# A change to a kernel

A Trainium2 kernel in raw Bass. Each change is traced through the code before it is run; then its result is given, and at the end why.

## The inputs

From the reference program:

~~~python
D_MODEL = 1024
BATCH = 1
SEQ = 512
DEPTH = 1
RMS_EPS = 1e-6
HG_HEADS = 4
HG_DK = 128
HG_DV = 128
HG_WIDTH = 512
HG_CHUNK = 64
RW_HEADS = 8
RW_HEAD = 64
RW_WIDTH = 512
RW_DECAY_LORA = 64
RW_AAA_LORA = 64
RW_GATE_LORA = 128
RW_GN_EPS = 64e-5
RW_COLS = 1792
IN_WIDTHS = (512, 512, 512, 512, 1792, 1024, 1024)
IN_COLS = 5888
PK_HEADS = 8
PK_DIM = 128
PK_HALF = 64
N_KEYS = 128
N_EXPERTS = 16384
PK_TOPK = 16
PEER_BLOCK = 128
PLE_DIM = 256
kernel_name = "hgrn2_rwkv7_peer_hybrid_block"
_drawn_inputs = setup_inputs
def setup_inputs(seed: int = 0) -> dict:
    key = jax.random.key(seed)
    ks = jax.random.split(key, 32)
    f32 = jnp.float32
    def nrm(k, shape, scale):
        return jax.random.normal(k, shape, f32) * scale
    def gain(k, shape):
        return 1.0 + 0.02 * jax.random.normal(k, shape, f32)
    return {
        "x": nrm(ks[0], (BATCH, SEQ, D_MODEL), 1.0),
        "p": nrm(ks[1], (DEPTH, BATCH, SEQ, PLE_DIM), 1.0),
        "norm_mix_w": gain(ks[2], (DEPTH, D_MODEL)),
        "w_in": nrm(ks[3], (DEPTH, D_MODEL, IN_COLS), D_MODEL ** -0.5),
        "hg_lb": nrm(ks[4], (DEPTH + 1, HG_WIDTH), 0.1),
        "hg_norm_w": gain(ks[5], (DEPTH, HG_WIDTH)),
        "rw_mu": jax.random.uniform(ks[6], (DEPTH, RW_COLS), f32),
        "rw_w0": jax.random.uniform(ks[7], (DEPTH, RW_WIDTH), f32, minval=-5.5, maxval=-0.5),
        "rw_w2": nrm(ks[8], (DEPTH, RW_DECAY_LORA, RW_WIDTH), 0.1),
        "rw_a0": nrm(ks[9], (DEPTH, RW_WIDTH), 0.1),
        "rw_a2": nrm(ks[10], (DEPTH, RW_AAA_LORA, RW_WIDTH), 0.1),
        "rw_g2": nrm(ks[11], (DEPTH, RW_GATE_LORA, RW_WIDTH), RW_GATE_LORA ** -0.5),
        "rw_k_k": 0.85 + nrm(ks[12], (DEPTH, RW_WIDTH), 0.02),
        "rw_k_a": gain(ks[13], (DEPTH, RW_WIDTH)),
        "rw_r_k": nrm(ks[14], (DEPTH, RW_WIDTH), 0.1),
        "rw_ln_w": gain(ks[15], (DEPTH, RW_WIDTH)),
        "rw_ln_b": nrm(ks[16], (DEPTH, RW_WIDTH), 0.02),
        "w_branch_hg": nrm(ks[17], (DEPTH, HG_WIDTH, D_MODEL), HG_WIDTH ** -0.5),
        "w_branch_rw": nrm(ks[18], (DEPTH, RW_WIDTH, D_MODEL), RW_WIDTH ** -0.5),
        "w_out": nrm(ks[19], (DEPTH, D_MODEL, D_MODEL), D_MODEL ** -0.5),
        "norm_ffn_w": gain(ks[20], (DEPTH, D_MODEL)),
        "peer_wq": nrm(ks[21], (DEPTH, D_MODEL, PK_HEADS * PK_DIM), D_MODEL ** -0.5),
        "peer_keys": nrm(ks[22], (DEPTH, 2, N_KEYS, PK_HALF), PK_HALF ** -0.5),
        "peer_u": nrm(ks[23], (DEPTH, N_EXPERTS, D_MODEL), D_MODEL ** -0.5),
        "peer_v": nrm(ks[24], (DEPTH, N_EXPERTS, D_MODEL), PK_HEADS ** -0.5),
        "norm_ple_w": gain(ks[25], (DEPTH, D_MODEL)),
        "ple_proj": nrm(ks[26], (DEPTH, PLE_DIM, D_MODEL), PLE_DIM ** -0.5),
        "ple_gate": nrm(ks[27], (DEPTH, D_MODEL, D_MODEL), D_MODEL ** -0.5),
        "final_norm_w": gain(ks[28], (D_MODEL,)),
    }
def setup_inputs(seed=0):
    import zlib
    import numpy as np
    out = dict(_drawn_inputs(seed))
    spreads = {}
    factors = {'hg_lb': 5.641,
     'hg_norm_w': 43.839,
     'rw_w2': 2.951,
     'rw_a0': 2.946,
     'rw_k_k': 126.347,
     'rw_k_a': 4.35,
     'rw_ln_w': 50.81,
     'rw_ln_b': 54.07,
     'norm_ple_w': 200.0,
     'final_norm_w': 20.478,
     'norm_ffn_w': 16.422}
    for name, (base, spread) in spreads.items():
        noise = np.random.default_rng([zlib.crc32(name.encode()), seed]).standard_normal(out[name].shape)
        drawn = base * np.exp(spread * noise) if base else spread * noise
        out[name] = __import__('jax').numpy.asarray(drawn.astype(out[name].dtype))
    for name, factor in factors.items():
        out[name] = (out[name] * factor).astype(out[name].dtype)
    return out
~~~

## The kernel

This version passes the check below. Parts that the changes do not touch are left out, as marked.

~~~python
from contextlib import ExitStack
import concourse.bass as bass
from concourse import mybir
F32 = mybir.dt.float32
I32 = mybir.dt.int32
U32 = mybir.dt.uint32
ALU = mybir.AluOpType
ACT = mybir.ActivationFunctionType
AX = mybir.AxisListType
P = 128
SEQ = 512
D = 1024
KD = D // P
NB = SEQ // P
EPS = 1e-6
GN_EPS = 64e-5
HG_HEADS = 4
RW_HEADS = 8
PAIRS = RW_HEADS // 2
RH = 64
LEVELS = [64, 32, 16, 8, 4, 2, 1]
STRIP = 256
RING = 3
PK_HEADS = 8
N_KEYS = 128
TOPK = 16
PLE = 256
CAND = [TOPK // (i + 1) for i in range(TOPK)]
N_CAND = sum(CAND)
EXP_HALF = 0.6065306597126334
# ... lines 31 to 36 stand in the diff
for _name, _n in [("norm_mix", 8), ("mu", 14), ("w0", 4), ("a0", 4), ("k_k", 4), ("k_a", 4), ("r_k", 4),
                  ("ln_w", 4), ("ln_b", 4), ("lb0", 4), ("lb1", 4), ("hg_norm", 4), ("norm_ple", 8)]:
    COLS[_name] = (_at, _n)
    _at += _n
N_COLS = _at
RW_STRIPS = [14, 10, 11, 8, 9, 12, 13]
FEATURE_STRIPS = RW_STRIPS + [0, 1, 2, 3, 6, 7]
TOKEN_STRIPS = [4, 5]
GATE_STRIPS = list(range(15, 23))
class Link:
    def __init__(self, eng, sem):
        self.eng, self.sem, self.n = eng, sem, 0
    def __call__(self, ins):
        ins.then_inc(self.sem, 1)
        self.n += 1
        self.eng.wait_ge(self.sem, self.n)
    def restart(self):
        self.eng.sem_clear(self.sem)
        self.n = 0
class Core:
    def __init__(self, nc, ctx):
        self.nc, self.phase_sems = nc, []
        self.const = ctx.enter_context(nc.sbuf_tensor("const", [P, 3072], F32))
        self.arena = ctx.enter_context(nc.sbuf_tensor("arena", [P, 97 * SLOT], F32))
        self.bank = [ctx.enter_context(nc.psum_tensor(f"bank{i}", [P, 512], F32)) for i in range(8)]
        at = 0
        def const(n):
            nonlocal at
            at += n
            return self.const[:, at - n:at]
        self.ident = const(P)
        self.ones_pair = const(P)
        self.ones_full = const(P)
        self.mask_t = const(len(LEVELS) * P).rearrange("p (l t) -> p l t", t=P)
        self.mask_n = const(len(LEVELS) * P).rearrange("p (l t) -> p l t", t=P)
        self.causal = const(2 * P).rearrange("p (a t) -> p a t", a=2)
        self.masks = self.const[:, 0:at]
        self.cols = const(N_COLS)
        self.lb = const(4)
        self.one_minus_lb = const(4)
        self.one_minus_ka = const(4)
        self.iota_cand = const(N_CAND)
        self.stats = const(64)
        self.zero_col = const(1)
    def sem(self, name):
        self.phase_sems.append(self.nc.alloc_semaphore(name=name))
        return self.phase_sems[-1]
    def end_phase(self):
# ... lines 85 to 99 left out
def make_constants(core, gp, made):
# ... lines 101 to 107 left out
    did(gp.affine_select(out=core.ident, in_=core.ident, pattern=[[-1, P]], compare_op=ALU.not_equal, fill=1.0,
# ... lines 109 to 119 left out
        for mask, half, lo in ((core.mask_t, 1, 0), (core.mask_n, 0, n_)):
# ... lines 121 to 126 left out
    did(gp.iota(core.iota_cand, pattern=[[1, N_CAND]], base=0, channel_multiplier=0,
                allow_small_or_imprecise_dtypes=True))
    assert n == N_CONSTANTS
def project(core, x, w_in_strips, params, w2, a2, g2):
    nc = core.nc
    m = mixer_inputs(core)
    bank = core.bank
# ... lines 134 to 186 left out
    with nc.Block() as block:
# ... lines 188 to 202 left out
        def _(pe):
# ... lines 204 to 206 left out
            for dk in range(KD):
                for b in range(NB):
                    if dk >= 2 and b == 0:
                        pe.wait_ge(h_ready, dk - 1)
                    ins = pe.transpose(bank[6 + dk % 2][:, b * P:(b + 1) * P], xs[:, b, dk * P:(dk + 1) * P], core.ident)
                ins.then_inc(turned, 1)
            pe.wait_ge(h_ready, KD)
            def strips(i, count):
                for s in range(count):
                    pe.wait_ge(strip_loaded[s], 16 * (i + 1))
                    for half in range(2):
                        tile = 2 * s + half
                        if not (isinstance(i, int) and i == 0):
# ... lines 220 to 256 left out
        def _(act):
# ... lines 258 to 264 left out
            for b in (0, 2):
                act.activation(xs[:, b, :], x_in[:, b, :], ACT.Copy, scale=rstd[:, b:b + 1]).then_inc(scaled_a, 1)
            act.wait_ge(loaded_p, 48)
            for dk in range(KD):
                act.wait_ge(turned, dk + 1)
                act.activation(m["h_t"][:, dk, :], bank[6 + dk % 2][:], ACT.Copy,
# ... lines 271 to 274 left out
            def take_rw(t):
# ... lines 276 to 278 left out
                act.activation(raw[t % 2][:, 1:SEQ + 1], bank[t % 6][:], ACT.Copy).then_inc(cols_taken, 1)
# ... lines 280 to 305 left out
            for j in range(12):
# ... lines 307 to 313 left out
                if not 4 <= j < 8:
                    dest = m["hq"][:, j, :] if j < 4 else m["hgo"][:, j - 8, :]
                    ins = act.activation(dest, bank[t % 6][:], ACT.Copy)
# ... lines 317 to 319 left out
            for t in range(n_feature, n_feature + 2 * NB):
                act.wait_ge(cols_ready, t + 1)
                s, b = divmod(t - n_feature, NB)
                act.activation(m["vh"][:, b, s * STRIP:(s + 1) * STRIP], bank[t % 6][:, 0:STRIP],
                               ACT.Copy).then_inc(cols_taken, 1)
        @block.vector
        def _(v):
# ... lines 327 to 337 left out
            v.tensor_scalar(mean, ssq, 1.0 / D, EPS, ALU.mult, ALU.add).then_inc(ms_ready, 1)
# ... lines 339 to 352 left out
            link(v.tensor_tensor(top, lb_t[:, 2, :], lb_t[:, 3, :], ALU.add))
            link(v.reciprocal(lb_t[:, 0, :], top))
            link(v.tensor_tensor(core.lb, lb_t[:, 2, :], lb_t[:, 0, :], ALU.mult))
            v.tensor_scalar(core.one_minus_lb, core.lb, -1.0, 1.0, ALU.mult, ALU.add)
            at, n = COLS["k_a"]
            link(v.tensor_scalar(core.one_minus_ka, core.cols[:, at:at + n], -1.0, 1.0, ALU.mult, ALU.add))
            def mix_shift(t):
# ... lines 360 to 362 left out
                v.scalar_tensor_tensor(out=dest, in0=diff[:, 0, :], scalar=core.col("mu", c),
                                       in1=raw[t % 2][:, 1:SEQ + 1], op0=ALU.mult, op1=ALU.add).then_inc(mixed, 1)
# ... lines 365 to 372 left out
            for j in range(PAIRS):
# ... lines 374 to 376 left out
                v.tensor_tensor_scan(m["cum"][:, j, :], chunk_ones, m["ld"][:, j, :], 0.0, ALU.mult, ALU.add)
            def finish_kk(j):
                a, k, kk = m["nb"][:, j, :], m["k"][:, j, :], m["kk"][:, j, :]
                v.wait_ge(lora_taken, 2 * j + 2)
                link(v.tensor_scalar(ka[:, 0, :], a, core.col("k_a", j), core.one_minus_ka[:, j:j + 1], ALU.mult, ALU.add))
# ... lines 382 to 391 left out
            for j in range(12):
# ... lines 393 to 399 left out
                elif j < 8:
                    h = j - 4
                    v.tensor_scalar(m["hcum"][:, h, :], sig[:, j % 2, :], core.one_minus_lb[:, h:h + 1],
                                    core.lb[:, h:h + 1], ALU.mult, ALU.add).then_inc(hg_used, 1)
                    v.wait_ge(hg_used, j + 1)
                    v.tensor_scalar(m["hk"][:, h, :], m["hcum"][:, h, :], -1.0, 1.0, ALU.mult,
                                    ALU.add).then_inc(f_ready, 1)
# ... lines 407 to 411 left out
            for h in range(HG_HEADS):
                ins = v.tensor_tensor_scan(m["hcum"][:, h, :], chunk_ones, ln_f[:, h, :], 0.0, ALU.mult, ALU.add)
            link(ins)
def mix(core):
    nc = core.nc
    m = mixer_inputs(core)
    bank = core.bank
# ... lines 419 to 461 left out
    with nc.Block() as block:
# ... lines 463 to 468 left out
        def _(act):
            act.wait_ge(first_state, 1)
            act.nop().then_inc(act_end, 1)
            with act.Fori(0, NB) as c:
# ... lines 473 to 476 left out
                act.activation(v_stage, m["v"][:, :, now], ACT.Copy).then_inc(s["staged"], 1)
                act.activation(v_h, m["vh"][:, bass.ds(c, 1), :], ACT.Copy)
                act.activation(k_stage, m["hk"][:, :, now], ACT.Copy).then_inc(s["staged"], 1)
# ... lines 480 to 488 left out
                act.activation(v_tok, heads_of(bank[6]), ACT.Copy).then_inc(s["tok_taken"], 1)
# ... lines 490 to 494 left out
                act.activation(k_tok, heads_of(bank[7]), ACT.Copy).then_inc(s["tok_taken"], 1)
                act.wait_ge(s["tok_ready"], after("tok_ready", c, 3))
                act.activation(b_tok, heads_of(bank[6]), ACT.Copy).then_inc(s["tok_taken"], 1)
                level_exp(2)
                act.wait_ge(s["tok_ready"], after("tok_ready", c, 4))
                act.activation(k_tok_h, heads_of(bank[7]), ACT.Copy).then_inc(s["tok_taken"], 1)
                for b in range(2):
                    act.wait_ge(s["x_first"], after("x_first", c, b + 1))
                    act.activation(x_n[:, 4 * b:4 * b + 4, :], heads_of(bank[head_bank["z"][b]]),
                                   ACT.Copy).then_inc(s["x_first_taken"], 1)
                for i in range(n_inv):
                    for b in range(2):
                        act.wait_ge(inv_y[b], c * n_inv + i + 1)
                        act.activation(y_sb[:, b], heads_of(bank[head_bank["y"][b]]),
                                       ACT.Copy).then_inc(inv_y_taken[b], 1)
# ... lines 510 to 512 left out
                for e in range(2):
                    ins = act.activation(rhs[:, 4 * e:4 * e + 4, :],
                                         bank[(2, 5)[e]][:, 0:PAIRS * RH].rearrange("p (j v) -> p j v", v=RH), ACT.Copy)
                ins.then_inc(s["rhs_taken"], 1)
                act.wait_ge(s["u_ready"], after("u_ready", c, 1))
                act.activation(u, bank[3][:].rearrange("p (h v) -> p h v", v=RH), ACT.Copy).then_inc(s["u_taken"], 1)
                act.wait_ge(s["hg_out"], after("hg_out", c, 1))
                act.activation(m["hq"][:, :, now], heads_of(bank[0]), ACT.Copy)
                act.wait_ge(s["out_ready"], after("out_ready", c, 1))
                act.activation(m["ld"][:, :, now], heads_of(bank[4]), ACT.Copy).then_inc(act_end, 1)
        @block.vector
        def _(v):
            link = Link(v, vector_link)
            v.wait_ge(first_state, 1)
            v.nop().then_inc(dve_end, 1)
            with v.Fori(0, NB) as c:
# ... lines 529 to 570 left out
                for j in range(PAIRS):
# ... lines 572 to 578 left out
                    if j == 0:
                        v.wait_ge(s["hg_scores"], after("hg_scores", c, 1))
                        v.tensor_tensor(att_t, heads_of(bank[0]), core.ident.unsqueeze(1).to_broadcast([P, HG_HEADS, P]),
                                        ALU.mult).then_inc(s["hg_att"], 1)
                    if j % 2 == 1:
# ... lines 584 to 587 left out
                        v.tensor_tensor(x_t[:, heads, :], x_t[:, heads, :],
                                        core.ident.unsqueeze(1).to_broadcast([P, 4, P]), ALU.add).then_inc(s["xt_first"], 1)
# ... lines 590 to 607 left out
                for h in range(HG_HEADS):
                    v.scalar_tensor_tensor(out=state_h[:, h, :], in0=state_h[:, h, :], scalar=e_inter[:, h, P - 1:P],
                                           in1=heads_of(bank[1])[:, h, :], op0=ALU.mult, op1=ALU.add)
                v.wait_ge(s["state_ready"], after("state_ready", c, 1))
                link(v.tensor_tensor(state, state_0, bank[6][:, 0:PAIRS * RH].rearrange("p (j v) -> p j v", v=RH), ALU.add))
# ... lines 613 to 615 left out
        def _(pe):
            pe.wait_ge(first_state, 1)
            pe.nop().then_inc(pe_end, 1)
            with pe.Fori(0, NB) as c:
# ... lines 620 to 623 left out
                def turn(src, to):
                    for j in range(4):
                        ins = pe.transpose(bank[to][:, j * P:(j + 1) * P], src[:, j, :], core.ident)
# ... lines 627 to 658 left out
                for b in range(2):
# ... lines 660 to 662 left out
                    for j in range(4):
                        ins = pe.transpose(bank[head_bank["z"][b]][:, j * P:(j + 1) * P], x_t[:, 4 * b + j, :], core.ident)
# ... lines 665 to 734 left out
                pe.nop().then_inc(pe_end, 1)
def finish(core, x, w_in_strips, g2, w_branch_hg, w_branch_rw, w_out, norm_ffn, wq):
    nc = core.nc
    m = mixer_inputs(core)
    bank = core.bank
# ... lines 740 to 748 left out
    x2 = core.slots(41, 8, D)[:, X2_AT[0], :]
# ... lines 750 to 787 left out
    with nc.Block() as block:
        @block.sync
        def _(sp):
# ... lines 791 to 804 left out
            sp.dma_start(x2, x[0:P, :]).then_inc(x_loaded, 16)
# ... lines 806 to 808 left out
        def _(pe):
# ... lines 810 to 853 left out
            for half in range(2):
                for k in range(4):
                    dk = 4 * half + k
                    ins = pe.transpose(bank[6 + half][:, k * P:(k + 1) * P], h_tok[:, dk * P:(dk + 1) * P], core.ident)
# ... lines 858 to 871 left out
        def _(act):
            act.wait_ge(g2_loaded, 16)
            act.nop().then_inc(gates_taken, 4)
            with act.Fori(0, PAIRS) as j:
                one = bass.ds(j, 1)
                act.wait_ge(y_done, j + 1)
                act.activation(g2_now, g2_all[:, bass.ds(j * P, P)], ACT.Copy).then_inc(g2_staged, 1)
# ... lines 879 to 893 left out
            act.activation(junk, x2, ACT.Square, accum_out=ssq).then_inc(squares, 1)
            act.wait_ge(ms_ready, 1)
            act.activation(root, mean, ACT.Sqrt).then_inc(x2_rooted, 1)
            for half in range(2):
                act.wait_ge(turned, half + 1)
                act.activation(h_t[:, 4 * half:4 * half + 4, :], bank[6 + half][:].rearrange("p (k t) -> p k t", t=P),
                               ACT.Copy).then_inc(turned_taken, 1)
            for h in range(PK_HEADS):
                act.wait_ge(q_ready, h + 1)
                act.activation(q_t[:, h, :], bank[h % 2][:, 0:P], ACT.Copy).then_inc(turned_taken, 1)
        @block.vector
        def _(v):
            link = Link(v, v_link)
            v.nop().then_inc(y_done, 1)
            with v.Fori(0, PAIRS) as j:
# ... lines 909 to 916 left out
                v.scalar_tensor_tensor(out=yc, in0=bank[4][:], scalar=-1.0 / RH, in1=y, op0=ALU.mult,
                                       op1=ALU.add).then_inc(centred, 1)
                v.wait_ge(o_sum, j + 1)
                v.tensor_scalar(o_root, bank[7][:], 1.0 / P, EPS, ALU.mult, ALU.add).then_inc(rooting, 1)
# ... lines 921 to 923 left out
                v.tensor_scalar(y_root, bank[4][:], 1.0 / RH, GN_EPS, ALU.mult, ALU.add).then_inc(rooting, 1)
# ... lines 925 to 927 left out
                link(v.tensor_scalar(out, yc, col("ln_w"), col("ln_b"), ALU.mult, ALU.add))
                link(v.tensor_tensor(out, out, rk, ALU.add))
# ... lines 930 to 937 left out
            for t in range(KD):
# ... lines 939 to 943 left out
                v.tensor_tensor(merged[:, t, :], gates_0[:, t, :], gates_0[:, KD + t, :], ALU.add).then_inc(merged_ready, 1)
            v.wait_ge(x_loaded, 16)
            for half in range(2):
                v.wait_ge(out_ready, half + 1)
                part = x2[:, half * 512:(half + 1) * 512]
                v.tensor_tensor(part, part, bank[4 + half][:], ALU.add).then_inc(x2_ready, 1)
            v.wait_ge(squares, 1)
            v.tensor_scalar(mean, ssq, 1.0 / D, EPS, ALU.mult, ALU.add).then_inc(ms_ready, 1)
# ... lines 952 to 954 left out
            v.scalar_tensor_tensor(out=h_tok, in0=x2, scalar=rstd, in1=norm_row, op0=ALU.mult,
                                   op1=ALU.mult).then_inc(h_ready, 1)
def experts(core, x, w_out, wq, keys_t, u_emb, v_emb, ple_gate, ple_proj, p_in, final_norm, out):
    nc = core.nc
    bank = core.bank
    m = mixer_inputs(core)
    turns = NB * PK_HEADS // 2
    per_block = PK_HEADS // 2
    picks = 2 * TOPK
    depth = 8
    diags = 4
    uses = picks // depth
    x2, h_tok, q_t = core.slots(41, 8, D), core.slots(33, 8, D), core.slots(49, 8)
    u_ring, v_ring = core.slots(0, 16, D), core.slots(57, 16, D)
# ... lines 969 to 972 left out
    diag = core.slots(31, 1, P)
    onehot = core.arena[:, 91 * SLOT:91 * SLOT + picks * N_CAND]
# ... lines 975 to 997 left out
        ap = core.arena[:, at:at + n]
        at += n
        if dt != F32:
            ap = ap.bitcast(dt)
        return ap if len(shape) == 1 else ap.rearrange("p (a b) -> p a b", b=shape[1])
    top, top_i, top_f = small(4, TOPK), small(4, TOPK, dt=U32), small(4, TOPK)
    cand, cand_id, cand_rest = small(2, N_CAND), small(2, N_CAND), small(2, N_CAND)
    best, best_i, best_f = small(2, TOPK), small(2, TOPK, dt=U32), small(2, TOPK)
    ids_f, shifted, weight = small(picks), small(2, TOPK), small(2, TOPK)
    total, inverse = small(2), small(2)
    gate_next, gate_now = small(2, TOPK), small(2, TOPK)
    ids = small(2, picks, dt=U32)
    dots, gelu, coef = small(2, TOPK), small(2, TOPK), small(2, TOPK)
    assert at <= 31 * SLOT
    keys_zero = core.sem("keys_zeroed")
    keys_loaded = core.sem("keys_loaded")
    ple_loaded = core.sem("ple_weights_loaded")
    u_loaded = [core.sem(f"u_row_loaded{i}") for i in range(depth)]
    v_loaded = [core.sem(f"v_row_loaded{i}") for i in range(depth)]
    u_used = core.sem("u_row_used")
    v_used = core.sem("v_row_used")
    q_staged = core.sem("query_staged")
    sc_ready = core.sem("key_scores_ready")
    sc_taken = core.sem("key_scores_taken")
    ids_ready = core.sem("ids_ready")
    shift_ready = core.sem("best_scores_shifted")
    exp_ready = core.sem("best_scores_exp")
    gelu_ready = core.sem("gelu_ready")
    coef_ready = core.sem("coefficients_ready")
    diag_ready = core.sem("diagonal_ready")
    acc_taken = core.sem("sum_taken")
    v_link = core.sem("experts_vector_link")
    carrier = core.sem("experts_gpsimd_wait_carrier")
    carrier_v = core.sem("experts_vector_wait_carrier")
    carrier_a = core.sem("experts_scalar_wait_carrier")
    branch_ready = core.sem("others_branch_ready")
    branch_used = core.sem("others_branch_used")
    merged_ready = core.sem("others_merged_ready")
    w_out_loaded = [core.sem(f"others_w_out_loaded{i}") for i in range(4)]
    wq_loaded = [core.sem(f"others_wq_loaded{i}") for i in range(4)]
    x_loaded = core.sem("others_x_loaded")
    out_ready = core.sem("others_w_out_summed")
    x2_ready = core.sem("others_x2_ready")
    squares = core.sem("others_squares_summed")
    ms_ready = core.sem("others_mean_squares_ready")
    rooted = core.sem("others_rooted")
    h_ready = core.sem("others_input_ready")
    turned = core.sem("others_input_turned")
# ... lines 1046 to 1051 stand in the diff
    end_ms = core.sem("end_mean_square_ready")
    end_rooted = core.sem("end_rooted")
    end_rstd_ready = core.sem("end_rstd_ready")
    end_turned = core.sem("end_inputs_turned")
    end_turned_taken = core.sem("end_inputs_turned_taken")
    end_gate = core.sem("end_gate_summed")
    end_proj = core.sem("end_proj_summed")
    end_gated = core.sem("end_gated")
# ... lines 1060 to 1065 stand in the diff
        return {5: (0, 1), 6: (2, 3, 4), 7: (5, 6, 7)}.get(q, ())
    with nc.Block() as block:
        @block.sync
        def _(sp):
            sp.wait_ge(keys_zero, 1)
            for c in range(2):
                sp.dma_start(keys[RH * c:RH * (c + 1), c * N_KEYS:(c + 1) * N_KEYS], keys_t[c]).then_inc(keys_loaded, 16)
            for i in range(4):
                sp.wait_ge(branch_ready, 4 * (i + 1))
                sp.dma_start(piece[i], w_out.rearrange("(k p) n -> p k n", p=P)[:, :, i * STRIP:(i + 1) * STRIP],
                             ).then_inc(w_out_loaded[i], 16)
            sp.wait_ge(merged_ready, KD)
            sp.dma_start(x_others, x[P:, :].rearrange("(b p) d -> p b d", p=P)).then_inc(x_loaded, 16)
            for i in range(4):
                sp.wait_ge(out_ready, 3 * (i + 1))
                sp.dma_start(piece[i], wq.rearrange("(k p) n -> p k n", p=P)[:, :, i * STRIP:(i + 1) * STRIP],
                             ).then_inc(wq_loaded[i], 16)
            sp.wait_ge(q_ready, PK_HEADS)
            sp.dma_start(ple_gate_sb, ple_gate.rearrange("(k p) n -> p k n", p=P)).then_inc(ple_loaded, 16)
            sp.dma_start(ple_proj_sb, ple_proj.rearrange("(k p) n -> p k n", p=P)).then_inc(ple_loaded, 16)
            sp.dma_start(p_sb, p_in.rearrange("(b p) d -> p b d", p=P)).then_inc(ple_loaded, 16)
            sp.dma_start(final_row, final_norm.partition_broadcast(P)).then_inc(ple_loaded, 16)
            for b in range(NB):
                sp.wait_ge(end_y, b + 1)
                sp.dma_start(out[b * P:(b + 1) * P, :], y_all[:, b, :]).then_inc(stored, 16)
            sp.wait_ge(stored, 16 * NB)
        @block.gpsimd
        def _(gp):
            gp.memset(keys, 0.0).then_inc(keys_zero, 1)
            def gather(n, parity, half):
                for table, ring, loaded, used in ((u_emb, u_ring, u_loaded, u_used), (v_emb, v_ring, v_loaded, v_used)):
                    for k in range(half * TOPK, (half + 1) * TOPK):
                        gp.wait_ge(used, picks * n + k + 1)
                        gp.sem_inc(carrier, 1)
                        gp.indirect_dma_start(ring[:, k % depth, :], None, table,
                                              bass.IndirectOffsetOnAxis(ap=ids[:, parity, k:k + 1], axis=0),
                                              ).then_inc(loaded[k % depth], 16)
            with gp.Fori(0, turns, 2) as n:
                for parity in range(2):
                    gp.wait_ge(ids_ready, n + parity + 1)
                    gp.sem_inc(carrier, 1)
                    gather(n + parity, parity, 0)
                    gather(n + parity, parity, 1)
        @block.tensor
        def _(pe):
            pe.nop().then_inc(v_used, depth)
            pe.wait_ge(keys_loaded, 32)
            def key_scores(n):
# ... lines 1114 to 1139 left out
            def turn_input(i):
# ... lines 1141 to 1145 left out
                for k in range(4):
                    dk = 4 * (i % 2) + k
                    ins = pe.transpose(bank[3 + i % 2][:, k * P:(k + 1) * P], h_tok[:, 1 + i // 2, dk * P:(dk + 1) * P],
                                       core.ident)
                ins.then_inc(turned, 1)
            def queries(h):
                if h == 0:
                    pe.wait_ge(turned_taken, 6)
                if h >= 2:
                    pe.wait_ge(q_taken, h - 1)
                if h % 2 == 0:
                    pe.wait_ge(wq_loaded[h // 2], 16)
                for k in range(KD):
                    ins = pe.matmul(bank[5 + h % 2][:, 0:SEQ - P], piece[h // 2][:, k, (h % 2) * P:(h % 2 + 1) * P],
                                    h_t[:, k, others], start=(k == 0), stop=(k == KD - 1))
                ins.then_inc(q_ready, 1)
            def rest_of_finish(q):
                if q < 2:
                    for t in range(4 * q, 4 * q + 4):
                        branches(t)
                for i in out_parts(q):
                    output(i)
                if q == 5:
                    for i in range(6):
                        turn_input(i)
                for h in query_heads(q):
                    queries(h)
            def end_inputs(b):
                pe.wait_ge(end_staged, b + 1)
                pe.wait_ge(end_free, b + 1)
                for k in range(2):
                    ins = pe.transpose(bank[7][:, k * P:(k + 1) * P], p_now[:, k * P:(k + 1) * P], core.ident)
                ins.then_inc(end_turned, 1)
                for half in range(2):
                    for k in range(4):
                        dk = 4 * half + k
                        ins = pe.transpose(bank[3 + half][:, k * P:(k + 1) * P], x_now[:, dk * P:(dk + 1) * P], core.ident)
                    ins.then_inc(end_turned, 1)
                pe.wait_ge(ple_loaded, 64)
                for half in range(2):
                    for k in range(KD):
                        if half == 0 and k % 4 == 0:
                            pe.wait_ge(end_turned_taken, 3 * b + 2 + k // 4)
                        ins = pe.matmul(bank[5 + half][:], x_t[:, k, :], ple_gate_sb[:, k, half * 512:(half + 1) * 512],
                                        start=(k == 0), stop=(k == KD - 1))
                    ins.then_inc(end_gate, 1)
            def end_projection(b):
                pe.wait_ge(end_turned_taken, 3 * b + 3)
                for half in range(2):
                    for k in range(2):
                        ins = pe.matmul(bank[(7, 3)[half]][:], p_t[:, k, :], ple_proj_sb[:, k, half * 512:(half + 1) * 512],
                                        start=(k == 0), stop=(k == 1))
                    ins.then_inc(end_proj, 1)
            def turn(n, more, ends=None):
# ... lines 1200 to 1205 stand in the diff
                    if ends is not None and k == 0:
                        end_inputs(ends)
                    if ends is not None and k == TOPK:
# ... lines 1209 to 1219 stand in the diff
                turn(n, True)
            def block_turns(g, last):
                for i in range(per_block):
                    turn(per_block * g + i, not (last and i == per_block - 1), g - 1 if i == 1 else None)
            with pe.Fori(1, NB - 1) as g:
                block_turns(g, False)
            block_turns(NB - 1, True)
            end_inputs(NB - 1)
            end_projection(NB - 1)
        @block.scalar
        def _(act):
            def stage_query(n):
                act.wait_ge(sc_ready, n)
                block_, pair = n // per_block, n % per_block
                act.activation(q_now, q_t[:, bass.ds(2 * pair, 2), bass.ds(block_ * P, P)], ACT.Copy).then_inc(q_staged, 1)
            def head(n, half):
                act.wait_ge(u_used, depth + picks * n + TOPK * (half + 1))
# ... lines 1237 to 1244 stand in the diff
                act.activation(weight, shifted, ACT.Exp).then_inc(exp_ready, 1)
            def root_rest():
                act.wait_ge(ms_ready, 1)
                act.activation(root, mean, ACT.Sqrt).then_inc(rooted, 1)
            def rest_of_finish(q):
                if q == 5:
                    for i in range(6):
                        act.wait_ge(turned, i + 1)
                        b = 1 + i // 2
                        act.activation(h_t[:, 4 * (i % 2):4 * (i % 2) + 4, b * P:(b + 1) * P],
                                       bank[3 + i % 2][:].rearrange("p (k t) -> p k t", t=P), ACT.Copy).then_inc(turned_taken, 1)
                for h in query_heads(q):
                    act.wait_ge(q_ready, h + 1)
                    act.activation(q_t[:, h, others], bank[5 + h % 2][:, 0:SEQ - P], ACT.Copy).then_inc(q_taken, 1)
            stage_query(0)
            softmax_exp(0)
            for n in range(per_block):
                if n == per_block - 1:
                    act.wait_ge(q_taken, 2)
                stage_query(n + 1)
                rest_of_finish(2 * n)
                head(n, 0)
                if 2 * n == 4:
                    root_rest()
                softmax_exp(n + 1)
                rest_of_finish(2 * n + 1)
                head(n, 1)
            act.wait_ge(q_taken, PK_HEADS)
            def end_inputs(b):
                act.wait_ge(ple_loaded, 64)
                act.wait_ge(acc_taken, per_block * (b + 1))
                act.wait_ge(end_free, b + 1)
                act.sem_inc(carrier_a, 1)
                x_b = x2[:, bass.ds((b + X2_AT[0]) % NB, 1), :]
                act.activation(p_now, p_sb[:, bass.ds(b, 1), :], ACT.Copy)
                act.activation(x_now, x_b, ACT.Copy).then_inc(end_staged, 1)
                act.activation(y_all[:, bass.ds(b, 1), :], x_b, ACT.Square, accum_out=end_ssq).then_inc(end_squared, 1)
                act.wait_ge(end_turned, 3 * b + 1)
                act.activation(p_t, bank[7][:, 0:2 * P].rearrange("p (k t) -> p k t", t=P), ACT.Copy).then_inc(end_turned_taken, 1)
                for half in range(2):
                    act.wait_ge(end_turned, 3 * b + 2 + half)
                    for k in range(4):
                        dk = 4 * half + k
                        ins = act.activation(x_t[:, dk, :], bank[3 + half][:, k * P:(k + 1) * P], ACT.Copy,
                                             scale=core.col("norm_ple", dk))
                    ins.then_inc(end_turned_taken, 1)
                act.wait_ge(end_ms, 2 * b + 1)
                act.activation(end_root, end_mean, ACT.Sqrt).then_inc(end_rooted, 1)
# ... lines 1293 to 1298 left out
            def end_norm(b):
# ... lines 1300 to 1302 left out
                act.activation(y_all[:, bass.ds(b, 1), :], x2[:, bass.ds((b + X2_AT[0]) % NB, 1), :], ACT.Square,
# ... lines 1304 to 1306 left out
            def block_turns(g, last):
                for i in range(per_block):
                    n = per_block * g + i
                    more = not (last and i == per_block - 1)
# ... lines 1311 to 1329 left out
        def _(v):
            link = Link(v, v_link)
            v.nop().then_inc(u_used, depth)
            v.nop().then_inc(end_free, 1)
            def select(n):
# ... lines 1335 to 1355 left out
                for i in range(8):
                    w = CAND[i]
                    v.tensor_tensor(cand[:, :, to:to + w], scores_[:, :, 0, i:i + 1].to_broadcast([P, 2, w]),
                                    scores_[:, :, 1, 0:w], ALU.add)
                    v.scalar_tensor_tensor(out=cand_id[:, :, to:to + w], in0=index_[:, :, 0, i:i + 1].to_broadcast([P, 2, w]),
                                           scalar=float(N_KEYS), in1=index_[:, :, 1, 0:w], op0=ALU.mult, op1=ALU.add)
                    to += w
                v.tensor_tensor(cand[:, :, to:], scores_[:, :, 0, 8:16], scores_[:, :, 1, 0:1].to_broadcast([P, 2, 8]), ALU.add)
                link(v.scalar_tensor_tensor(out=cand_id[:, :, to:], in0=index_[:, :, 0, 8:16], scalar=float(N_KEYS),
                                            in1=index_[:, :, 1, 0:1].to_broadcast([P, 2, 8]), op0=ALU.mult, op1=ALU.add))
# ... lines 1366 to 1378 left out
                v.tensor_tensor(shifted, best, best[:, :, 0:1].to_broadcast([P, 2, TOPK]), ALU.subtract).then_inc(shift_ready, 1)
                link(v.tensor_copy(best_f, best_i))
                hot = onehot.rearrange("p (k c) -> p k c", c=N_CAND)
                link(v.tensor_tensor(hot, best_f.rearrange("p h k -> p (h k)").unsqueeze(2).to_broadcast([P, picks, N_CAND]),
                                     core.iota_cand.unsqueeze(1).to_broadcast([P, picks, N_CAND]), ALU.is_equal))
                hot4 = onehot.rearrange("p (h k c) -> p h k c", h=2, c=N_CAND)
                link(v.tensor_tensor(hot4, hot4, cand_id.unsqueeze(2).to_broadcast([P, 2, TOPK, N_CAND]), ALU.mult))
                link(v.tensor_reduce(ids_f, hot, AX.X, ALU.add))
                v.tensor_copy(ids[:, bass.ds(n % 2, 1), :], ids_f).then_inc(ids_ready, 1)
            def softmax_rest(n):
                v.wait_ge(exp_ready, n + 1)
                link(v.tensor_reduce(total, weight, AX.X, ALU.add))
                link(v.reciprocal(inverse, total))
                link(v.tensor_tensor(gate_next, weight, inverse.unsqueeze(2).to_broadcast([P, 2, TOPK]), ALU.mult))
            def merge(t):
# ... lines 1394 to 1398 left out
                v.tensor_tensor(merged[:, t, :], gates[:, t, :], gates[:, KD + t, :], ALU.add).then_inc(merged_ready, 1)
            def residual(i):
# ... lines 1401 to 1404 left out
                v.tensor_tensor(part, part, bank[3 + i % 4][:, 0:STRIP], ALU.add).then_inc(x2_ready, 1)
            def mean_squares():
# ... lines 1407 to 1411 left out
                v.tensor_scalar(mean, mean, 1.0 / D, EPS, ALU.mult, ALU.add).then_inc(ms_ready, 1)
# ... lines 1413 to 1424 left out
            def take_sum(n):
                for half in range(2):
                    v.wait_ge(v_used, depth + picks * (n + 1))
                    at = (n // per_block + X2_AT[0]) % NB
                    part = x2[:, bass.ds(at, 1), half * 512:(half + 1) * 512]
                    ins = v.tensor_tensor(part, part, bank[half][:], ALU.add)
                ins.then_inc(acc_taken, 1)
                v.wait_ge(acc_taken, n + 1)
                v.sem_inc(carrier_v, 1)
            def end_mean_square(b, i):
                v.wait_ge(end_squared, 2 * b + i + 1)
                v.tensor_scalar((end_mean, mean_3)[i], (end_ssq, ssq_3)[i], 1.0 / D, EPS, ALU.mult, ALU.add).then_inc(end_ms, 1)
            def end_reciprocal(b, i):
                v.wait_ge(end_rooted, 2 * b + i + 1)
                v.reciprocal((end_rstd, rstd_3)[i], (end_root, root_3)[i]).then_inc(end_rstd_ready, 1)
            def end_x_half(b, half):
                cols = slice(half * 512, (half + 1) * 512)
                v.wait_ge(end_gated, 2 * b + half + 1)
                v.wait_ge(end_proj, 2 * b + half + 1)
                link(v.tensor_tensor(x_now[:, cols], x_now[:, cols], bank[(7, 3)[half]][:], ALU.mult))
                x_b = x2[:, bass.ds((b + X2_AT[0]) % NB, 1), cols]
                v.tensor_tensor(x_b, x_b, x_now[:, cols], ALU.add).then_inc(end_x, 1)
            def end_output(b):
                v.wait_ge(end_rstd_ready, 2 * b + 2)
                v.scalar_tensor_tensor(out=y_all[:, bass.ds(b, 1), :], in0=x2[:, bass.ds((b + X2_AT[0]) % NB, 1), :],
                                       scalar=rstd_3, in1=final_row, op0=ALU.mult, op1=ALU.mult).then_inc(end_y, 1)
            def end_step(b, q, k):
                if (q, k) == (2, 5):
                    end_mean_square(b, 0)
                if (q, k) == (2, 11):
                    end_reciprocal(b, 0)
                if q == 3 and k in (11, 13):
                    end_x_half(b, (k - 11) // 2)
                if (q, k) == (3, 15):
                    v.wait_ge(end_x, 2 * b + 2)
                    v.sem_inc(end_free, 1)
                if (q, k) == (4, 5):
                    end_mean_square(b, 1)
                if (q, k) == (4, 11):
                    end_reciprocal(b, 1)
                if (q, k) == (4, 13):
                    end_output(b)
            def dot_products(n, half, i=None, b=None):
                h = h_tok[:, bass.ds(n // per_block, 1), :]
                for k in range(half * TOPK, (half + 1) * TOPK):
                    v.wait_ge(u_loaded[k % depth], 16 * (uses * n + k // depth + 1))
                    row = u_ring[:, k % depth, :]
                    v.scalar_tensor_tensor(out=row, in0=row, scalar=1.0, in1=h, op0=ALU.mult, op1=ALU.mult,
                                           accum_out=dots[:, half, k % TOPK:k % TOPK + 1]).then_inc(u_used, 1)
                    if isinstance(n, int) and n < per_block:
                        rest_of_finish(2 * n + half, k % TOPK)
                    if k == 9 and not (isinstance(n, int) and n == 0):
                        take_sum(n - 1)
                    if i in (1, 2):
                        end_step(b, 2 * i + half, k % TOPK)
# ... lines 1480 to 1485 stand in the diff
                link(v.tensor_copy(gate_now, gate_next))
                dot_products(n, 0, i, b)
                coefficients(n, 0)
                norms = isinstance(n, int) and n == 2
                if norms:
                    mean_squares()
                if more:
# ... lines 1493 to 1502 stand in the diff
            link.restart()
            for n in range(per_block):
                turn(n, True)
            def block_turns(g, last):
                for i in range(per_block):
                    turn(per_block * g + i, not (last and i == per_block - 1), i, g - 1)
            with v.Fori(1, NB - 1) as g:
                block_turns(g, False)
            block_turns(NB - 1, True)
            take_sum(turns - 1)
            b = NB - 1
            end_mean_square(b, 0)
            end_reciprocal(b, 0)
            end_x_half(b, 0)
            end_x_half(b, 1)
            end_mean_square(b, 1)
            end_reciprocal(b, 1)
            end_output(b)
def hybrid_block(nc, x, strips, params, w2, a2, g2, w_branch_hg, w_branch_rw, w_out, norm_ffn, wq, keys_t, u_emb, v_emb,
                 ple_gate, ple_proj, p_in, final_norm, out):
    with ExitStack() as ctx:
        core = Core(nc, ctx)
        project(core, x, strips, params, w2, a2, g2)
        core.end_phase()
        mix(core)
        finish(core, x, strips, g2, w_branch_hg, w_branch_rw, w_out, norm_ffn, wq)
        experts(core, x, w_out, wq, keys_t, u_emb, v_emb, ple_gate, ple_proj, p_in, final_norm, out)
def kernel(**inputs):
    import numpy as np
    import concourse.bacc as bacc
    from concourse.bass_utils import run_bass_kernel_spmd
    a = {name: np.asarray(value) for name, value in inputs.items()}
    vectors = [a["norm_mix_w"], a["rw_mu"], a["rw_w0"], a["rw_a0"], a["rw_k_k"], a["rw_k_a"], a["rw_r_k"], a["rw_ln_w"],
               a["rw_ln_b"], a["hg_lb"][0], a["hg_lb"][1], a["hg_norm_w"], a["norm_ple_w"]]
    arrays = {
        "x": a["x"][0],
        "w_in_strips": a["w_in"][0].reshape(KD, P, -1, STRIP).transpose(2, 1, 0, 3),
        "params": np.concatenate([vector.reshape(-1, P).T for vector in vectors], axis=1),
        "w2": a["rw_w2"][0], "a2": a["rw_a2"][0], "g2": a["rw_g2"][0],
        "w_branch_hg": a["w_branch_hg"][0], "w_branch_rw": a["w_branch_rw"][0], "w_out": a["w_out"][0],
        "norm_ffn": a["norm_ffn_w"][0], "wq": a["peer_wq"][0], "keys_t": a["peer_keys"][0].transpose(0, 2, 1),
        "u_emb": a["peer_u"][0], "v_emb": a["peer_v"][0], "ple_gate": a["ple_gate"][0], "ple_proj": a["ple_proj"][0],
        "p_in": a["p"][0, 0], "final_norm": a["final_norm_w"],
    }
    arrays = {name: np.ascontiguousarray(value) for name, value in arrays.items()}
    nc = bacc.Bacc("TRN2", target_bir_lowering=False, num_devices=1)
    args = [nc.dram_tensor(name, value.shape, mybir.dt.from_np(value.dtype), kind="ExternalInput").ap()
# ... lines 1550 to 1554 left out
~~~

## The check

Each version is built for the chip and then run in the instruction-level simulator with its race detector on. The run must end, and the outputs must be finite and agree with the reference within bounds. A version can fail by a data race, a semaphore race, a deadlock, NaN or inf, wrong values, a read of memory that it has not written, or a refusal by the build. The simulator fills memory that was never written with NaN and refuses most reads of bytes that still belong to an earlier tile. The race detector takes semaphore waits and drains, with what follows from them, as order. Queue order serves between TensorE's matmuls and transposes, except in the row-tile case below; on another engine it does not order a compute instruction's write after an earlier compute instruction's read, whatever the distance. It also counts as data races, when nothing orders them, two engines on one PSUM bank and 32-partition quadrant, reads included; two matmuls from different row tiles of one tiling mode into one bank and quadrant; and two Pool instructions in which different Q7 cores both read or both write the same 16 partitions, the cores being counted from each operand's start partition. A wait on an engine's compute instruction covers its earlier compute instructions. Most reads of SBUF or PSUM bytes last written under another tensor's name are refused, padding included.

## Change 1, to the kernel above

~~~diff
--- before.py
+++ after.py
@@ -31,6 +31,7 @@
 LOWEST = -3.0e38
 N_CONSTANTS = 9 + 6 * len(LEVELS)
 SLOT = 512
+VECTOR_ROWS = [9, 11, 13, 15, 17, 19, 21, 23, 25, 27, 29, 31]
 X2_AT = [3, 0, 1, 2]
 COLS = {}
 _at = 0
@@ -1046,6 +1047,7 @@
     turned_taken = core.sem("others_input_turned_taken")
     q_ready = core.sem("others_queries_ready")
     q_taken = core.sem("others_queries_taken")
+    v_added = core.sem("v_row_added_by_vector")
     end_free = core.sem("end_buffers_free")
     end_staged = core.sem("end_inputs_staged")
     end_squared = core.sem("end_squares_summed")
@@ -1060,6 +1062,17 @@
     end_x = core.sem("end_x_ready")
     end_y = core.sem("end_output_ready")
     stored = core.sem("end_output_stored")
+    def vector_sums(n, k):
+        return isinstance(n, int) and n < per_block and k in VECTOR_ROWS
+    def tensor_rows(n):
+        return [k for k in range(picks) if not vector_sums(n, k)]
+    def diagonal(n, k):
+        return tensor_rows(n).index(k)
+    def diagonals_before(n):
+        few = picks - len(VECTOR_ROWS)
+        return few * n if isinstance(n, int) and n < per_block else picks * n - (picks - few) * per_block
+    def vector_count(n, k):
+        return len(VECTOR_ROWS) * n + sum(row <= k for row in VECTOR_ROWS)
     def out_parts(q):
         return {2: range(0, 5), 3: range(5, 10), 4: range(10, 12)}.get(q, ())
     def query_heads(q):
@@ -1200,6 +1213,7 @@
                 if more:
                     key_scores(n + 1)
                 first_block = isinstance(n, int) and n < per_block
+                last_row = tensor_rows(n)[-1]
                 for k in range(picks):
                     if first_block and k % TOPK == 0:
                         rest_of_finish(2 * n + k // TOPK)
@@ -1209,11 +1223,15 @@
                         end_projection(ends)
                     if k == 0 and not (isinstance(n, int) and n == 0):
                         pe.wait_ge(acc_taken, n)
+                    if vector_sums(n, k):
+                        pe.wait_ge(v_added, vector_count(n, k))
+                        pe.nop().then_inc(v_used, 1)
+                        continue
                     pe.wait_ge(v_loaded[k % depth], 16 * (uses * n + k // depth + 1))
-                    pe.wait_ge(diag_ready, picks * n + k + 1)
+                    pe.wait_ge(diag_ready, diagonals_before(n) + diagonal(n, k) + 1)
                     for half in range(2):
-                        ins = pe.matmul(bank[half][:], diag[:, k % diags, :], v_ring[:, k % depth, half * 512:(half + 1) * 512],
-                                        start=(k == 0), stop=(k == picks - 1))
+                        ins = pe.matmul(bank[half][:], diag[:, diagonal(n, k) % diags, :], v_ring[:, k % depth, half * 512:(half + 1) * 512],
+                                        start=(k == 0), stop=(k == last_row))
                     ins.then_inc(v_used, 1)
             key_scores(0)
             for n in range(per_block):
@@ -1237,8 +1255,14 @@
                 act.activation(gelu[:, half, :], dots[:, half, :], ACT.Gelu).then_inc(gelu_ready, 1)
                 act.wait_ge(coef_ready, 2 * n + half + 1)
                 for k in range(TOPK * half, TOPK * (half + 1)):
-                    act.wait_ge(v_used, depth + picks * n + k - diags + 1)
-                    act.activation(diag[:, k % diags, :], core.ident, ACT.Copy,
+                    if vector_sums(n, k):
+                        continue
+                    d = diagonal(n, k)
+                    if d >= diags:
+                        act.wait_ge(v_used, depth + picks * n + tensor_rows(n)[d - diags] + 1)
+                    elif not (isinstance(n, int) and n == 0):
+                        act.wait_ge(v_used, depth + picks * (n - 1) + tensor_rows(n - 1)[d - diags] + 1)
+                    act.activation(diag[:, d % diags, :], core.ident, ACT.Copy,
                                    scale=coef[:, half, k % TOPK:k % TOPK + 1]).then_inc(diag_ready, 1)
             def softmax_exp(n):
                 act.wait_ge(shift_ready, n + 1)
@@ -1480,6 +1504,17 @@
             def coefficients(n, half):
                 v.wait_ge(gelu_ready, 2 * n + half + 1)
                 v.tensor_tensor(coef[:, half, :], gelu[:, half, :], gate_now[:, half, :], ALU.mult).then_inc(coef_ready, 1)
+            def add_rows(n, half):
+                if not any(vector_sums(n, k) for k in range(TOPK * half, TOPK * (half + 1))):
+                    return
+                v.wait_ge(coef_ready, 2 * n + half + 1)
+                for k in range(TOPK * half, TOPK * (half + 1)):
+                    if vector_sums(n, k):
+                        v.wait_ge(v_loaded[k % depth], 16 * (uses * n + k // depth + 1))
+                        x_b = x2[:, X2_AT[0], :]
+                        v.scalar_tensor_tensor(out=x_b, in0=v_ring[:, k % depth, :], scalar=coef[:, half, k % TOPK:k % TOPK + 1],
+                                               in1=x_b, op0=ALU.mult, op1=ALU.add).then_inc(v_added, 1)
+                        v.wait_ge(v_added, vector_count(n, k))
             def turn(n, more, i=None, b=None):
                 if not (isinstance(n, int) and n == 0):
                     v.wait_ge(coef_ready, 2 * n)
@@ -1493,10 +1528,12 @@
                     select(n + 1)
                 if norms:
                     normed()
+                add_rows(n, 0)
                 dot_products(n, 1, i, b)
                 coefficients(n, 1)
                 if more:
                     softmax_rest(n + 1)
+                add_rows(n, 1)
                 link.restart()
             select(0)
             softmax_rest(0)
~~~

### Trace

1. The diff, hunk by hunk.
- Hunk 1 adds `VECTOR_ROWS`, the 12 odd rows 9 to 31.
- Hunk 2 adds semaphore `v_added`.
- Hunk 3 adds the helpers `vector_sums`, `tensor_rows`, `diagonal`, `diagonals_before`, `vector_count`.
- Hunk 4 adds `last_row` in TensorE's `turn`.
- Hunk 5 makes TensorE skip vector rows with a wait on `v_added` and a `nop` that raises `v_used`. It changes the `diag_ready` count, the `diag` slot and `stop` for banks 0 and 1.
- Hunk 6 makes ScalarE's `head` skip vector rows and changes its `v_used` wait and `diag` slot.
- Hunk 7 adds VectorE's `add_rows`, which reads `v_ring` and `coef`, updates `x2[:, 3, :]`, and raises and waits on `v_added`.
- Hunk 8 calls `add_rows(n, 0)` and `add_rows(n, 1)`.

2. Constants. `picks` = 32, `depth` = 8, `diags` = 4, `uses` = 4, `per_block` = 4, `turns` = 16. For n = 0..3, `tensor_rows` = [0..8, 10, 12, ..., 30], which is 9 + 11 = 20 = `few`. `last_row` = 30. For other n, integer or register, all 32 rows remain.

3. `diag_ready` counts. ScalarE raises it 20 times per turn for n < 4, so `diagonals_before` gives 0, 20, 40, 60. At n = 4 it gives 128 − 48 = 80 = 4·20, and at n = 15 it gives 480 − 48 = 432 = 80 + 11·32. The counts match. Both 20 and 32 divide by 4, so `d % diags` continues across turns.

4. Reuse of `diag` slots. At n = 0, k = 12: d = 10, slot 2, and the wait is on `tensor_rows[6]` = 6, `v_used >= 15`, row 6's matmul. At k = 18: d = 13, `tensor_rows[9]` = 10, value 8 + 10 + 1 = 19. At n = 1, d = 0: `tensor_rows(0)[-4]` = 24, value 33; row 24 has d = 16, slot 0. At n = 4 in the loop, `tensor_rows(n - 1)[-4]` = 28 gives 8 + 96 + 29 = 133, where 129 was needed. That is stricter and still reachable. If `v_used` counted rows in order, every reuse would be covered; step 9 tests that premise.

5. `v_added`. `vector_count(0, 9)` = 1, `(0, 15)` = 4, `(0, 31)` = 12, `(3, 31)` = 48. Each add is followed by `v.wait_ge(v_added, vector_count(n, k))`, which orders the chain on `x_b`. Only VectorE raises it. `v.wait_ge(coef_ready, 2 * n + half + 1)` orders the `coef` read after its write. All operands are fp32 SBUF from partition 0, legal for VectorE.

6. Can the waits form a cycle through the gather? GpSimd issues u rows 0-15, v rows 0-15, u rows 16-31, v rows 16-31, and v row k waits `v_used >= 32n + k + 1`, meaning row k − 8 is released.
- v8..v15 need rows 0..7, all TensorE rows, which need `coefficients(n, 0)`. That precedes `add_rows(n, 0)`, so rows 9-15 load.
- v16 needs value 17, row 8. v17 needs 18, the nop of row 9, which needs the first add, already possible. u16..u31 are issued before these and need only `u_used` from half 0 and then half 1's dots.
- v24 needs row 16's matmul, which follows `coefficients(n, 1)`. v25 needs row 17's nop, which needs the add of row 17, loaded after row 9. v31 needs row 23 likewise.
- Next turn: u0..u7 need half 1's dots and `ids_ready` from `select(n + 1)`, both earlier on VectorE.

No cycle appears in the printed lines. The bodies of `branches`, `output`, `normed` and VectorE's `rest_of_finish` are left out. TensorE reaches `rest_of_finish(2n + 1)` after row 15's nop, and VectorE calls its counterpart after `add_rows(n, 0)`, which is a consistent order.

7. `x2[:, 3, :]`. Its other writer in these turns is `take_sum`, with `at = (0 + 3) % 4` = 3. It ends with `v.wait_ge(acc_taken, n + 1)`, so later adds follow it. An add before `take_sum` is closed by its own `v_added` wait. `finish` wrote these bytes as part of the same `arena` tensor. ScalarE's `end_inputs(0)` waits `acc_taken >= 4`, raised by `take_sum(3)` after the last add. These accesses are ordered.

8. The arithmetic. `diag` = ident·coef gives coef[p]·v[p, :] summed in PSUM and added to x2; the add does the same directly for the vector rows. `start=(k == 0)` stays on a TensorE row, and `stop` falls on row 30. The sums agree.

9. Does `v_used` still count rows in order? It now has two kinds of increment: `ins.then_inc(v_used, 1)` on the matmul, and `pe.nop().then_inc(v_used, 1)`. The Trainium skill's page "PSUM — Partial Sum Buffer" states that a nop runs on the sequencer, which waits only for earlier instructions to be dispatched, so its increment can fire while a matmul is in flight and is no completion signal. The nop of row 9 waits only on `v_added >= 1`. Nothing makes it wait for row 8's matmul.
- In turn 0, `v_used` is 16 after row 7. The increment to 17 can come from row 8's matmul or from row 9's nop. VectorE's add of row 9 needs only `v_loaded[1] >= 32` and `coef_ready >= 1`, so it is independent of row 8's matmul.
- GpSimd's `gp.wait_ge(used, picks * n + k + 1)` for v16 waits for exactly 17. Unless lines left out have already made GpSimd wait for row 8's matmul, two different increments can meet that wait. If the nop could meet it in place of row 8's matmul, the gather would overwrite `v_ring[:, 0, :]` while that matmul still reads it.
- The same question arises for value 19 (row 10 or row 11's nop), on which ScalarE waits before rewriting `diag` slot 1 for row 18, and GpSimd for v18.
- At the turn's end the count itself is safe: `take_sum` waits for 8 + 32 = 40, and that needs all increments, unless row 0 of the next turn adds one, which `pe.wait_ge(acc_taken, n)` blocks.

The nop at the block's start, `pe.nop().then_inc(v_used, depth)`, has no matmul on `v_used` before it, so it does not cover this case. No printed drain or wait closes the gap between row 8's matmul and row 9's nop.

10. Weighing. Counts, slots, `x2` ordering and values close, and no deadlock shows. The open fault is the nop's increment, unordered against the preceding matmul's increment on the same semaphore. It is structural, present on every schedule from turn 0, row 9. If the wait at value 17 is ambiguous, it comes before the gather it guards, so the semaphore race would be met ahead of the resulting overlap on `v_ring` slot 0. A pass would need the detector to order the nop behind the matmul by TensorE's queue order. The forecast is a semaphore race on `v_used`.

Verdict before the run: it fails with a semaphore race (chance of passing: 30 in 100).

### Result

The version failed with a semaphore race.

~~~text
SemaphoreRace: PE (I-3567) increments semaphore 195:v_row_used from 17 to 18 and is not ordered after Activation (I-5774)'s wait for it >= 14, which can be met by PE (I-3553) (incremented it to 14) and also by this update: on hardware the wait may pass after either.
~~~

## Trying a fix

Step 9 found this. The update from 17 to 18 is row 9's `nop`; the wait for 14 is ScalarE's at `k = 10`, meant for row 5's matmul. The repair tried here orders each `nop` behind every earlier `v_used` increment, at its one source rather than at each waiter.

~~~diff
--- before.py
+++ after.py
@@ -1226,4 +1226,5 @@
                     if vector_sums(n, k):
                         pe.wait_ge(v_added, vector_count(n, k))
+                        pe.wait_ge(v_used, depth + picks * n + k)
                         pe.nop().then_inc(v_used, 1)
                         continue
~~~

Before row k's `nop`, `v_used` stands at exactly `depth + picks * n + k` once all earlier rows have completed: 17 for row 9, 39 for row 31. TensorE alone raises it, so the wait needs only its own earlier work and adds no cycle. Later matmuls follow the `nop` in program order. The remaining risks are a detector that does not order a matmul after a preceding `nop`, and a second race in left-out lines; both look small. Chance of passing: 88 in 100.

The patched version passed the check.

The run confirms that the added `pe.wait_ge(v_used, depth + picks * n + k)` puts each of the 12 in-loop nops of a turn behind all earlier increments of `v_used`; it settles nothing about a chip, where the patched version was not run. It cures the fault and keeps all of `VECTOR_ROWS`. It gives up an overlap: TensorE's queue now waits for the preceding row's matmul to complete before it goes past a vector row.

## Why change 1 failed

An increment that a wait for at least a count did not count is safe when it is ordered after the wait, or after the increments that the wait counted. Row 9's nop was ordered after neither.

The nop follows row 8's wait for `diag_ready` 9. That covers ScalarE's wait for 13, made for row 8's diagonal, but not its next one. With rows 5 to 8 in flight, the nop can therefore stand in for row 5's matmul. A chip could then overwrite `diag` slot 1 while that matmul reads it (not run). The Trainium skill's page "PSUM — Partial Sum Buffer" states that a nop's increment is no completion signal.

Before the change, every in-loop increment of `v_used` sat on a matmul, and that page says matmuls complete in program order. The only nop on `v_used` came before any matmul that raises it.

The trace in hindsight. Step 9 decided it and holds in its main point: nothing orders row 9's nop against row 8's matmul increment on `v_used`. It compared the nop only with row 8's matmul and looked at the waits for 17 and 19, while the run stopped at a wait made for row 5's matmul, so the nop can overtake four rows. The result settles step 10's doubt: queue order did not order the nop behind the matmuls. The waits for 17 and 19 are ordered in the patched version. The counts of steps 3 to 5 are borne out by its pass, and so is step 6's finding of no deadlock. Steps 6 and 7 rested partly on left-out bodies such as `rest_of_finish`, `normed` and `residual`.

To carry over. When a change adds a `nop` increment to a semaphore that matmuls also raise as a completion count, list every wait on that semaphore whose value lies among the rows possibly still in flight. For each, check that the nop is ordered after the wait or after the increments that the wait counts; it can race if it is ordered after neither.
